# A change to a kernel

A Trainium2 kernel in Tile. Each change is traced through the code before it is run; then its result is given, and at the end why.

## The inputs

From the reference program:

~~~python
D_MODEL = 1024
BATCH = 1
SEQ = 256
DEPTH = 1
N_META = 16
MIX_WIDTH = D_MODEL
POOL_WIDTH = MIX_WIDTH // 2
POOL_WINDOWS = (2, 4, 8, 16)
N_POOL_GROUPS = 4
POOL_GROUP = POOL_WIDTH // N_POOL_GROUPS
GLA_HEADS = 4
GLA_VDIM = MIX_WIDTH - POOL_WIDTH
GLA_HEAD_V = GLA_VDIM // GLA_HEADS
GLA_KDIM = GLA_VDIM // 2
GLA_HEAD_K = GLA_KDIM // GLA_HEADS
GATE_RANK = 16
GATE_NORMALIZER = 16.0
CHUNK = 64
N_GROUPS = 4
EXPERTS_PER_GROUP = 4
N_EXPERTS = N_GROUPS * EXPERTS_PER_GROUP
TOP_K_IN_GROUP = 2
EXPERT_HIDDEN = D_MODEL // 4
EPS = 1e-6
IN_COLS = POOL_WIDTH + 2 * GLA_KDIM + 2 * GLA_VDIM + GATE_RANK
SPLIT_POINTS = (POOL_WIDTH,
                POOL_WIDTH + GLA_KDIM,
                POOL_WIDTH + 2 * GLA_KDIM,
                POOL_WIDTH + 2 * GLA_KDIM + GLA_VDIM,
                POOL_WIDTH + 2 * GLA_KDIM + 2 * GLA_VDIM)
DEPTH_2 = 2
GRID_W = 64
CTX_LEN = 256
HEAD_DIM = 64
MIX_WIDTH_2 = D_MODEL
A_HEADS = 6
A_KV = 2
A_WINDOW = 128
A_BLOCK = 128
def setup_inputs(seed=0):
    out = dict(first_inputs(seed))
    for name, value in second_inputs(seed + 1).items():
        if name != "x":
            out[name + "_2"] = value
    return out
def setup_inputs(seed=0):
    import zlib
    import numpy as np
    out = dict(_drawn_inputs(seed))
    spreads = {}
    factors = {'b_router_group': 6.407,
     'b_router_expert': 8.0,
     'b_ada_2': 2.781,
     'norm_ffn1_2': 8.0,
     'norm_mix_2': 8.0,
     'q_norm_glob_2': 8.0,
     'k_norm_glob_2': 8.0,
     'sink_win_2': 8.0,
     'rpb_nbr_2': 8.0,
     'norm_ffn2_2': 8.0,
     'norm_final_2': 2.821}
    for name, (base, spread) in spreads.items():
        noise = np.random.default_rng([zlib.crc32(name.encode()), seed]).standard_normal(out[name].shape)
        drawn = base * np.exp(spread * noise) if base else spread * noise
        out[name] = __import__('jax').numpy.asarray(drawn.astype(out[name].dtype))
    for name, factor in factors.items():
        out[name] = (out[name] * factor).astype(out[name].dtype)
    return out
~~~

## The kernel

This version passes the check below. Parts that the changes do not touch are left out, as marked.

~~~python
from collections import deque
import numpy as np
import concourse.bacc as bacc
import concourse.bass as bass
import concourse.tile as tile
from concourse import mybir
from concourse.bass_utils import run_bass_kernel_spmd
F32 = mybir.dt.float32
F32R = mybir.dt.float32r
I32 = mybir.dt.int32
AF = mybir.ActivationFunctionType
OP = mybir.AluOpType
AX = mybir.AxisListType
PSUM = bass.MemoryType.PSUM
P = 128
D = 1024
KD = D // P
T = 256
NM = 16
E = 16
FF = 2816
THIRDS = ((0, 8), (8, 8), (16, 6))
EPS = 1e-6
NH = 6
X = slice(0, 256)
C = slice(256, 512)
XC = slice(0, 512)
XM = slice(0, 272)
V_GAIN = 0
V_BADA = 80
V_BGATE = 224
V_GNW = 226
V_PSC = 227
V_QG = 231
V_KG = 233
V_SINK = 235
V_RB = 247
NV = 267
G_MIX, G_FFN, G_FIN, G_F1, G_M2, G_F2, G_OUT = 0, 1, 2, 3, 5, 7, 9
Q_TILES = [(0, 3), (1, 4), (2, 5), (6, 8), (7, 9), (10, 11), (12, 13), (14, 15)]
class Free:
    def __init__(self, tiles):
        self.q = deque(tiles)
        self.extra = deque()
        self.ids = set()
        self.limit = 0
    def lend(self, tiles, limit):
        self.extra = deque(tiles)
        self.ids = {id(t) for t in tiles}
        self.limit = limit
    def end(self):
        assert len(self.extra) == len(self.ids)
        self.lend([], 0)
    def has(self, i):
        return bool(self.q) or (i < self.limit and bool(self.extra))
    def get(self, i=None):
        if i is not None and i < self.limit and self.extra:
            return self.extra.popleft()
        return self.q.popleft()
    def put(self, t):
        (self.extra if id(t) in self.ids else self.q).append(t)
class Unit:
    def __init__(self, rhs, nk, epi, off=0):
        self.rhs, self.nk, self.epi, self.off = rhs, nk, epi, off
        self.bank = None
class Program:
    def __init__(self, tc, I, out):
        self.tc, self.nc, self.I, self.out = tc, tc.nc, I, out
        self.bg = []
    def tick(self):
        self.cols = 0
        self.now += 1.3
        self.pump()
        for g in list(self.bg):
            self.step(g)
    def work(self, cols):
        self.cols += cols
        if self.cols >= 3000:
            self.tick()
    def step(self, g):
        try:
            next(g)
            return True
        except StopIteration:
            if g in self.bg:
                self.bg.remove(g)
            return False
    def start(self, g):
        self.bg.append(g)
        return g
    def drain(self, g):
        self.until(lambda: g not in self.bg)
    def until(self, cond):
        n = 0
        while not cond():
            self.tick()
            n += 1
            assert n < 2000
    def need(self, free):
        self.until(lambda: free.q)
        return free.get()
    def take(self, free):
        while not free.q:
            yield
        return free.get()
    def take_n(self, n):
        while len(self.banks.q) < n:
            yield
        return [self.banks.get() for _ in range(n)]
    def plan(self, mains, adas=(), first=0):
        adas = list(adas)
        out = [("a", a) for a in adas[:first]]
        adas = adas[first:]
        done = 0
        for n, m in enumerate(mains):
            out.append(("m", m))
            upto = min(len(adas), len(adas) * (n + 1) // max(1, len(mains) - 12))
            out += [("a", a) for a in adas[done:upto]]
            done = upto
        return out
    def ada_units(self, l, ms):
        return [(l, m, k) for m in ms for k in range(KD)]
    def raw_src(self, e):
        kind, x = e
        if kind == "a":
            l, m, k = x
            return self.I["w_ada"][l, k * P:(k + 1) * P, m * D:(m + 1) * D], D
        return x
    def dma_ahead(self):
        while self.p_dma < len(self.order) and self.raws.has(self.p_dma):
            i = self.p_dma
            ap, n = self.raw_src(self.order[i])
            t = self.raws.get(i)
            dst = t[:, :n]
            if len(ap.shape) == 3:
                dst = dst.rearrange("p (k c) -> p k c", c=ap.shape[2])
            self.nc.sync.dma_start(dst, ap)
            self.t_dma = max(self.t_dma, self.now + 2.0) + 1.5 * n / 1024
            self.raw_of[i] = (t, self.t_dma)
            self.p_dma = i + 1
    def next_of(self, kind, i):
        while i < len(self.order) and self.order[i][0] != kind:
            i += 1
        return i
    def here(self, i):
        return i in self.raw_of and self.raw_of[i][1] <= self.now
    def emit_hi(self):
        i = self.p_hi
        n = self.raw_src(self.order[i])[1]
        hl = self.hls.get(i)
        self.nc.scalar.copy(hl[0][:, :n], self.raw_of[i][0][:, :n])
        self.hl_of[i] = hl
        self.p_hi = self.next_of("m", i + 1)
    def emit_lo(self):
        i = self.p_lo
        n = self.raw_src(self.order[i])[1]
        hi, lo = self.hl_of[i]
        raw = self.raw_of.pop(i)[0]
        self.nc.vector.tensor_sub(lo[:, :n], raw[:, :n], hi.bitcast(F32)[:, :n])
        self.raws.put(raw)
        self.p_lo = self.next_of("m", i + 1)
        self.ahead += 1
    def pump(self):
        self.dma_ahead()
        if self.here(self.p_ada):
            self.ada_mm()
        if self.hold and self.ahead > 1:
            return
        if self.p_lo < self.p_hi:
            self.emit_lo()
            self.dma_ahead()
        if self.here(self.p_hi) and self.hls.has(self.p_hi):
            self.emit_hi()
    def get(self):
        i = self.cur
        while self.p_lo <= i:
            self.dma_ahead()
            while i not in self.raw_of:
                self.ada_mm()
                self.dma_ahead()
            self.now = max(self.now, self.raw_of[i][1] + 1.0)
            if self.p_hi <= i:
                self.emit_hi()
            self.emit_lo()
        self.ahead -= 1
        self.cur = self.next_of("m", i + 1)
        return i
    def w(self, i, c):
        return [t.rearrange("p (k c) -> p k c", c=c) if t.shape[1] % c == 0
                else t[:, :t.shape[1] // c * c].rearrange("p (k c) -> p k c", c=c)
                for t in self.hl_of[i]]
    def done(self, i):
        self.hls.put(self.hl_of.pop(i))
    def mm(self, u, cols, ks=None, start=True, stop=True, parts="HhL"):
# ... lines 195 to 201 left out
        for k in ks:
            for j, (a, b) in enumerate(prods):
                nc.tensor.matmul(o, a[:, k, :], b[:, k, cols], start=start and k == ks[0] and j == 0,
                                 stop=stop and k == ks[-1] and j == len(prods) - 1, skip_group_check=True)
            self.work(len(prods) * n)
    def run(self, u, cols, ks=None):
        u.wi = self.get()
        if u.bank is None:
            u.bank = self.need(self.banks)
        self.mm(u, cols, ks)
        self.done(u.wi)
        u.epi(u, cols, True)
    def run_halves(self, us, before=None, after=None):
        for s, cols in ((1, C), (0, X)):
            if before:
                before(s)
            for n, u in enumerate(us):
                if s == 1:
                    u.wi = self.get()
                    u.bank = self.need(self.banks)
                lead = before and n < 2
                self.mm(u, cols, start=s == 1, parts="HL" if lead else "HhL", stop=not lead)
# ... lines 224 to 231 left out
            if after:
                after(s)
    def rsqrt(self, ssq, n, scale, parts=None):
        nc = self.nc
        v, y, t = self.small.get(), self.small.get(), self.small.get()
# ... lines 237 to 251 left out
    def gain(self, g, k):
        return self.vec[:, V_GAIN + 8 * g + k:V_GAIN + 8 * g + k + 1]
    def mod(self, l, m, s, k):
        return self.modT[:, l, m, s, k:k + 1]
    def square_in(self, k, cols, src=None):
        nc = self.nc
        src = self.h[:, k, cols] if src is None else src
        self.square_add()
        if k == 0:
            nc.scalar.square(self.ssq[:, cols], src)
            return
        t = self.tmps.get()
        nc.scalar.square(t[:, :cols.stop - cols.start], src)
        self.square = (t, cols)
    def square_add(self):
        if self.square:
            t, cols = self.square
            acc = self.ssq[:, cols]
            self.nc.vector.tensor_add(acc, acc, t[:, :cols.stop - cols.start])
            self.tmps.put(t)
            self.square = None
    def ssq_tiles(self, b, cols):
        src = [self.ssq[:, cols]]
        if self.square and self.square[1] == cols:
            t, _ = self.square
            src.append(t[:, :256])
            self.square = None
            self.tmps.put(t)
        for j in range(2):
            for n, a in enumerate(src):
                self.nc.tensor.matmul(b[:, j:j + 1], a[:, j * P:(j + 1) * P], self.ones, start=n == 0,
                                      stop=n == len(src) - 1)
    def bcast(self, b, c0, rs, j, n=P):
        self.nc.tensor.matmul(b[:, c0:c0 + n], rs[:n, j:j + 1].to_broadcast([n, P]), self.ident[:n, :n],
                              start=True, stop=True)
    def norm(self, cols, A, B=None, xn=None):
        nc = self.nc
        self.hold += 1
        yield
        b = yield from self.take(self.banks)
        self.ssq_tiles(b, cols)
        rs = self.rsqrt(b[:, 0:2], 2, 1.0 / D)
        self.banks.put(b)
        yield
        yield
        b = yield from self.take(self.banks)
        for j in range(2):
            self.bcast(b, j * P, rs, j)
# ... lines 300 to 303 left out
    def scaled(self, cols, A, B, bc, xn=None):
# ... lines 305 to 310 left out
        def first(k):
            tt, uh = slot(k), self.uH[:, k, cols]
            nc.vector.scalar_tensor_tensor(tt, self.h[:, k, cols], A(k), bc, op0=OP.mult, op1=OP.mult)
            if B is None:
                nc.scalar.copy(uh, tt)
            else:
                nc.scalar.activation(uh, tt, AF.Identity, bias=B(k))
        def second(k):
            tt, uh, ul = slot(k), self.uH[:, k, cols], self.uL[:, k, cols]
            if B is None:
                nc.vector.tensor_sub(ul, tt, uh.bitcast(F32))
            else:
                nc.vector.scalar_tensor_tensor(ul, tt, B(k), uh.bitcast(F32), op0=OP.add, op1=OP.subtract)
        for k in range(lead):
            first(k)
        yield
        for k in range(KD):
            second(k)
            if k + lead < KD:
                first(k + lead)
            if k % 2 == 1 and k < KD - 1:
                yield
        for t in ts:
            self.tmps.put(t)
    def ada_mm(self):
        nc = self.nc
        i = self.p_ada
        l, m, k = self.order[i][1]
        raw = self.raw_of.pop(i)[0]
        if k == 0:
            self.ada_bank = self.need(self.banks)
        for c in range(4):
            nc.tensor.matmul(self.ada_bank[32 * c:32 * c + 32, :256], self.cs[:, k, :],
                             raw[:, 256 * c:256 * (c + 1)], start=k == 0, stop=k == KD - 1)
        self.raws.put(raw)
        self.p_ada = self.next_of("a", i + 1)
        if k == KD - 1:
            self.start(self.ada_end(l, m, self.ada_bank))
    def ada_end(self, l, m, b):
        nc = self.nc
        t = self.adat
        nc.scalar.copy(t, b[:, :256])
        self.banks.put(b)
        yield
        yield
        yield
        b = yield from self.take(self.banks)
        for hh in range(2):
            nc.tensor.transpose(b[:, hh * P:(hh + 1) * P], t[:, hh * P:(hh + 1) * P], self.ident)
        yield
        bv = b[:, :256].rearrange("p (h c r) -> p r c h", h=2, c=4)
        o = V_BADA + (l * 9 + m) * 8
        for s in range(2):
            dst = self.modT[:, l, m, s, :]
            nc.vector.tensor_add(dst.rearrange("p (c h) -> p c h", h=2), bv[:, s],
                                 self.vec[:, o:o + 8].rearrange("p (c h) -> p c h", h=2))
            if m % 3 == 1:
                g = V_GAIN + 8 * ((G_F1, G_M2, G_F2)[m // 3] + l)
                nc.vector.scalar_tensor_tensor(dst, dst, 1.0, self.vec[:, g:g + 8], op0=OP.add, op1=OP.mult)
            elif m in (2, 8):
                nc.vector.tensor_scalar_mul(dst, dst, 0.5)
        self.banks.put(b)
        self.mod_done.add((l, m))
    def mod_ready(self, l, ms):
        self.until(lambda: all((l, m) in self.mod_done for m in ms))
    def ffn_plan(self, l, w):
        g, u, d = (self.I[f"w_ffn{w}_{n}"] for n in ("gate", "up", "down"))
        out = []
        for f0, nf in THIRDS:
            for f in range(f0, f0 + nf):
                out += [(g[l, f], D), (u[l, f], D)]
            out += [(d[l, m, :, f0:f0 + nf, :], nf * P) for m in range(KD)]
        return out
    def swiglu(self, g, f):
        nc = self.nc
        def epi(u, cols, last):
            t = self.tmps.get()
            tt = t[:, :cols.stop - cols.start]
            nc.scalar.activation(tt, g.bank[:, cols], AF.Silu)
            nc.vector.tensor_mul(tt, tt, u.bank[:, cols])
            self.split_out(self.hidH[:, f, cols], self.hidL[:, f, cols], tt)
            self.tmps.put(t)
            if last:
                self.banks.put(g.bank)
                self.banks.put(u.bank)
        return epi
    def residual(self, l, mi, m, square):
        nc = self.nc
        def epi(u, cols, last):
            for s, cc in ((1, C), (0, X)):
                if cc.start >= cols.start and cc.stop <= cols.stop:
                    h = self.h[:, m, cc]
                    nc.vector.scalar_tensor_tensor(h, u.bank[:, cc], self.mod(l, mi, s, m), h,
                                                   op0=OP.mult, op1=OP.add)
            if square:
                self.square_in(m, cols)
            if last:
                self.banks.put(u.bank)
        return epi
    def nop(self, u, cols, last):
        pass
    def ffn(self, l, w, both, before, after):
        mi = 2 if w == 1 else 8
        cols = XC if both else X
        hid = (self.hidH, self.hidL)
        uu = (self.uH, self.uL)
        for t, (f0, nf) in enumerate(THIRDS):
            gu = []
            for f in range(nf):
                g = Unit(uu, KD, self.nop)
                gu += [g, Unit(uu, KD, self.swiglu(g, f))]
            if t == 0:
                if both:
                    self.run_halves(gu[:NH], before=before)
                    gu = gu[NH:]
                else:
                    before(0)
            for u in gu:
                self.run(u, cols)
            last = t == len(THIRDS) - 1
            dn = [Unit(hid, nf, self.residual(l, mi, m, last)) for m in range(KD)]
            if last and both:
                for u in dn[:8 - NH]:
                    self.run(u, cols)
                self.run_halves(dn[8 - NH:], after=after)
            else:
                for u in dn:
                    self.run(u, cols)
                if last:
                    after(0)
    def mix_plan(self, l):
        I = self.I
        out = []
        for kind, a in self.mix_units(l):
            if kind == "vwg":
                out += [(I["w_v_wg"][l, a], D)]
            elif kind == "vc":
                out += [(I["w_v_c"][l, a], 768)]
            else:
                out += [(I["w_qk"][l, a], D)]
        return out + [(I["w_out2"][l, m], D) for m in range(KD)]
    def mix_units(self, l):
        q = lambda *ix: [("q", i) for i in ix]
        vc = [("vc", a) for a in range(4)]
        vwg = [("vwg", 0), ("vwg", 1)]
        if l == 0:
            return q(8, 0, 1, 2, 10, 11) + vwg + q(9, 3, 4) + vc + q(12, 5, 6, 7)
        return q(8, 10, 11, 12, 0, 1, 2) + vwg + q(9, 3, 4) + vc + q(5, 6, 7)
    def split_out(self, H, L, src, scale=1.0):
        nc = self.nc
        if scale == 1.0:
            nc.scalar.copy(H, src)
            nc.vector.tensor_sub(L, src, H.bitcast(F32))
        else:
            nc.scalar.activation(H, src, AF.Copy, scale=scale)
            nc.vector.scalar_tensor_tensor(L, src, scale, H.bitcast(F32), op0=OP.mult, op1=OP.subtract)
    def rope_tail(self, raw, H, L):
        nc = self.nc
        rh, rl = yield from self.take(self.ropes)
# ... lines 470 to 486 left out
    def qk_dst(self, i):
        return (self.hidH, self.hidL, i) if i < 8 else (self.kH, self.kL, i - 8)
# ... lines 489 to 491 left out
        def epi(u, cols, last):
            if cols.stop == 512:
                self.split_out(H[:, j, C], L[:, j, C], u.bank[:, C], sc)
            if cols.start == 0:
                self.start(tail(u))
        def tail(u):
            raw = yield from self.take(self.raw2)
            self.nc.scalar.activation(raw, u.bank[:, X], AF.Copy, scale=sc)
            self.banks.put(u.bank)
            yield from self.rope_tail(raw, H[:, j, X], L[:, j, X])
            self.raw2.put(raw)
            self.have.add(i)
        return epi
    def post_c(self, i):
        H, L, j = self.qk_dst(i)
        sc = 0.125 if i < 8 else 1.0
        def epi(u, cols, last):
            self.split_out(H[:, j, cols], L[:, j, cols], u.bank[:, cols], sc)
            if last:
                self.banks.put(u.bank)
                self.have.add(i)
        return epi
# ... lines 514 to 518 left out
        def epi(u, cols, last):
            self.start(tail(u, cols))
# ... lines 521 to 561 left out
    def v_units(self, name, ws, c0, width, per):
# ... lines 563 to 565 left out
        banks = [self.need(self.banks) for _ in range(2 if both else 4)]
# ... lines 567 to 580 left out
        for n, b in enumerate(banks):
            if both:
                s = b.rearrange("p (t c) -> p t c", t=2)
                H, L = (v[:, 2 * n:2 * n + 2, c0:c0 + width] for v in (self.vH, self.vL))
            else:
                s = b[:, :width]
                H, L = (v[:, n, c0:c0 + width] for v in (self.vH, self.vL))
# ... lines 588 to 590 left out
    def bias_load(self, src):
        for j in range(2):
            self.nc.gpsimd.dma_start(self.bias[:, j, X], src[:, j, :])
    def attention(self, l, items):
        nc = self.nc
        I = self.I
# ... lines 597 to 649 left out
        def soft2(it):
            st, n = it["st"], it["n"]
            if it["i"] < 3:
                nc.vector.tensor_add(st[:, 4:4 + n], st[:, 4:4 + n], st[:, 8:8 + n])
            nc.vector.reciprocal(st[:, 4:4 + n], st[:, 4:4 + n])
            for c in range(n):
                pj = it["P"][:, c, :] if n == 2 else it["P"][:, c // 2, 256 * (c % 2):256 * (c % 2) + 256]
                if c == 1 and n == 2:
                    nc.scalar.mul(pj, pj, st[:, 4 + c:5 + c])
                else:
                    nc.vector.tensor_scalar_mul(pj, pj, st[:, 4 + c:5 + c])
            self.small.put(st)
        def transposes(it):
            it["T"] = []
            for j in range(2):
                b = yield from self.take(self.banks)
                it["T"].append(b)
                for a in range(4):
                    src = it["P"][:, j, a * P:(a + 1) * P]
                    o = a if it["k"] == "x" else 2 * (a % 2) + a // 2
                    nc.tensor.transpose(b[:, o * P:(o + 1) * P], src, self.ident)
            self.probs.put(it["P"])
        def t_out(it):
            PH, PL = self.pt
            for j, b in enumerate(it["T"]):
                if it["k"] == "x":
                    H, L = (t.rearrange("p (k q) -> p k q", q=256)[:, :, j * P:(j + 1) * P] for t in (PH, PL))
                    s = b.rearrange("p (k q) -> p k q", q=P)
                else:
                    H, L = (t[:, 512 * j:512 * j + 512] for t in (PH, PL))
                    s = b
                self.split_out(H, L, s)
                self.banks.put(b)
        def values(it):
            i, r = it["i"], it["r"]
            vc = slice(0, 128) if i < 3 else slice(128, 256) if i < 5 else slice(256 + 128 * (i - 5), 384 + 128 * (i - 5))
            PH, PL = (t.rearrange("p (k q) -> p k q", q=256) for t in self.pt)
# ... lines 687 to 696 left out
        def v_out(it):
            i, b = it["i"], it["V"]
            for n, (rr, ks, dk) in enumerate(it["subs"]):
                rows = slice(64 * rr, 64 * rr + 64)
                cc = X if it["k"] == "x" else C
                self.split_out(self.hidH[rows, i, cc], self.hidL[rows, i, cc], b[rows, 256 * n:256 * n + 256])
            self.banks.put(b)
            self.y_left[i] -= 1
# ... lines 705 to 731 left out
        need = lambda i: [i, (8, 8, 8, 9, 9, 10, 11, 12)[i], "vwg" if i < 5 else "vc"]
# ... lines 733 to 748 left out
    def mix(self, l, before, after):
        both = l == 0
        uu = (self.uH, self.uL)
        self.have = set()
        self.bias_load(self.I["mask"])
        def qk(i):
            if i < 3 or i == 8:
                epi = self.post_a(i)
            elif i in (3, 4, 9):
                epi = self.post_b(l, i)
            else:
                epi = self.post_c(i)
            return Unit(uu, KD, epi)
        units = self.mix_units(l)
        nh = NH if both else 4
        self.run_halves([qk(i) for _, i in units[:nh]], before=before)
        att = self.attention(l, self.att_items(l))
        n = nh
        while n < len(units):
            kind, i = units[n]
            if kind == "vwg":
                self.raws.end()
                self.hls.end()
                self.v_units("vwg", 2, 0, 256, 4)
                n += 2
                self.start(att)
            elif kind == "vc":
                self.v_units("vc", 4, 256, 384, 2)
                n += 4
            else:
                self.run(qk(i), XC if both or i >= 8 else X)
                n += 1
        k1, k2 = (0, 1, 2, 3, 4), (5, 6, 7)
        self.until(lambda: all(self.y_left[i] == 0 for i in k1))
        y = (self.hidH, self.hidL)
        us = [Unit(y, KD, self.residual(l, 5, m, True)) for m in range(KD)]
        cols = XC if both else X
        for u in us[:4]:
            u.wi = self.get()
            u.bank = self.need(self.banks)
            self.mm(u, cols, k1, stop=False)
        self.drain(att)
        f = lambda v: v.rearrange("p a c -> p (a c)")
        self.hls.lend([self.pt] + [(f(self.vH)[:, 1024 * a:1024 * a + 1024], f(self.vL)[:, 1024 * a:1024 * a + 1024])
                                   for a in range(2)], self.mix_end[l])
        for u in us[:4]:
            self.mm(u, cols, k2, start=False)
            self.done(u.wi)
            u.epi(u, cols, True)
        if both:
            self.run_halves(us[4:], after=after)
        else:
            for u in us[4:]:
                self.run(u, X)
            after(0)
        self.hls.end()
    def block1_plan(self):
        I = self.I
        out = [(I["w_in1"][t], D) for t in range(17)]
        out += [(I["w_out1"][a, m], D) for a in range(2) for m in range(4)]
        gu = lambda e: [(I[f"w_expert_{n}"][e, f], D) for f in range(2) for n in ("gate", "up")]
        dn = lambda e: [(I["w_expert_down"][e, hf], D) for hf in range(2)]
        out += gu(0)
        for e in range(1, E):
            out += gu(e) + dn(e - 1)
        return out + dn(E - 1)
    def norm_mix(self):
        nc = self.nc
        hM = self.hM
        sqm = self.b1.tile([P, KD, NM], F32, name="sqm")
# ... lines 819 to 828 left out
        def parts(v):
            nc.vector.memset(v[:, 2:3], 1.0)
            nc.vector.tensor_scalar(v[:, :2], b[:, :2], 1.0 / D, EPS, op0=OP.mult, op1=OP.add)
            nc.vector.tensor_scalar(v[:NM, 2:3], b[:NM, 2:3], 1.0 / D, EPS, op0=OP.mult, op1=OP.add)
# ... lines 833 to 839 left out
        for k in range(KD):
            t = self.tmps.get()
            tt = t[:, XM]
            A = self.gain(G_MIX, k)
# ... lines 844 to 850 left out
    def pool_mix(self, g, ext):
# ... lines 852 to 871 left out
        H, L = self.hidH[:, g, X], self.hidL[:, g, X]
# ... lines 873 to 876 left out
    def gla(self):
        nc = self.nc
        t1 = lambda name, shape: self.b1.tile(shape, F32, name=name)
# ... lines 880 to 894 left out
        nc.scalar.activation(e, e, AF.Exp, scale=-1.0)
# ... lines 896 to 906 left out
        nc.scalar.activation(z, z, AF.Exp, scale=1.0 / 16)
# ... lines 908 to 957 left out
        S = t1("S", [P, 2, 4, 256])
# ... lines 959 to 1038 left out
    def router(self, xn):
# ... lines 1040 to 1046 left out
        t1 = lambda name, shape: self.b1.tile(shape, F32, name=name)
# ... lines 1048 to 1060 left out
        g = lg[:, :, 0:4]
        def argmax(dst, src, mx):
            nc.vector.tensor_reduce(mx, src, axis=AX.X, op=OP.max)
            nc.vector.tensor_tensor(dst, src, bc4(mx), op=OP.is_equal)
            nc.vector.tensor_mul(dst, dst, first)
            nc.vector.tensor_reduce(m2, dst, axis=AX.X, op=OP.max)
            nc.vector.tensor_tensor(dst, dst, bc4(m2), op=OP.is_equal)
# ... lines 1068 to 1080 left out
        nc.vector.tensor_reduce(m, es, axis=AX.X, op=OP.max)
        nc.vector.tensor_sub(es, es, bc4(m))
        nc.scalar.activation(es, es, AF.Exp)
        nc.vector.tensor_reduce(pg, eg, axis=AX.X, op=OP.add)
        nc.vector.reciprocal(pg, pg)
        yield
        nc.vector.tensor_reduce(m, es, axis=AX.X, op=OP.add)
# ... lines 1088 to 1175 left out
        bv = b[:, :4].rearrange("p (j a) -> p a j", a=2)
        r1 = self.rsqrt(bv[:, 0], 2, 1.0 / D)
        r12 = self.small.get()
        def parts(v):
            nc.vector.tensor_mul(v[:, :2], r1[:, :2], r1[:, :2])
            nc.vector.tensor_mul(v[:, :2], v[:, :2], bv[:, 1])
            nc.vector.tensor_scalar(v[:, :2], v[:, :2], 1.0 / D, EPS, op0=OP.mult, op1=OP.add)
# ... lines 1183 to 1197 left out
    def final_scale(self, b):
        for k in range(KD):
            h = self.h[:, k, X]
            self.nc.vector.scalar_tensor_tensor(h, h, self.gain(G_FIN, k), b[:, C], op0=OP.mult, op1=OP.mult)
            if k % 2 == 1:
                yield
        self.banks.put(b)
    def block1(self):
        nc, I = self.nc, self.I
        t1 = lambda name, shape, dt=F32: self.b1.tile(shape, dt, name=name)
# ... lines 1208 to 1227 left out
        uu = (self.uH, self.uL)
        def ev(name, dst, n, scale=1.0, parts=P):
            def epi(u, cols, last):
                if scale == 1.0:
                    nc.scalar.copy(dst, u.bank[:parts, cols])
                else:
                    nc.scalar.activation(dst, u.bank[:parts, cols], AF.Copy, scale=scale)
                self.banks.put(u.bank)
                self.b1have.add(name)
            return epi
        def ev_pool(g):
            def epi(u, cols, last):
                nc.scalar.copy(exts[g][:, 16:272], u.bank[:, X])
                nc.scalar.copy(exts[g][:, 0:16], u.bank[:, 256:272])
                self.banks.put(u.bank)
                self.start(self.pool_mix(g, exts[g]))
            return epi
# ... lines 1245 to 1279 left out
    def block1_moe(self, fx, norm_c):
        nc, I = self.nc, self.I
        t1 = lambda name, shape: fx.tile(shape, F32, name=name)
        self.b1 = fx
        self.wr = t1("wr", [P, KD, 20])
        nc.gpsimd.dma_start(self.wr, I["wr"])
        self.first4 = t1("first4", [P, 4])
        for j in range(4):
            nc.vector.memset(self.first4[:, j:j + 1], float(4 - j))
        self.w2 = t1("w2", [P, KD, 2])
        nc.vector.memset(self.w2[:, :, 0], 1.0)
        gf = self.vec[:, V_GAIN + 8 * G_FIN:V_GAIN + 8 * G_FIN + 8]
        nc.vector.tensor_mul(self.w2[:, :, 1], gf, gf)
        self.xn = t1("xn", [P, KD, 256])
        self.drain(self.start(self.norm(X, lambda k: self.gain(G_FFN, k), xn=self.xn)))
        self.sqf = self.xn
        self.wA = self.wAt
        def after(mp, b):
            h = self.h[:, 2 * mp:2 * mp + 2, X]
            nc.vector.tensor_add(h, h, b.rearrange("p (m t) -> p m t", m=2))
            nc.scalar.square(self.sqf[:, 2 * mp:2 * mp + 2, :], h)
        def mod_in():
            self.mod_ready(0, (0, 1, 2))
            gf = self.vec[:, V_GAIN + 8 * G_FIN:V_GAIN + 8 * G_FIN + 8]
            nc.vector.tensor_mul(self.wA, gf, self.modT[:, 0, 1, 0, :])
            for k in range(KD):
                self.square_in(k, C)
            norm_c()
        self.moe({11: mod_in}, after)
        return self.start(self.moe_end(lambda k: self.mod(0, 0, 0, k)))
    def build(self):
        tc, nc, I = self.tc, self.nc, self.I
        b1 = self.block1_plan()
        order = self.plan(b1[:37], self.ada_units(0, (0, 1, 2)), first=0) + self.plan(b1[37:])
        order += self.plan(self.ffn_plan(0, 1), self.ada_units(0, range(3, 9)))
        limits = [len(order)]
        self.mix_v = [len(order) + NH]
        order += self.plan(self.mix_plan(0))
        self.mix_end = [len(order)]
        order += self.plan(self.ffn_plan(0, 2), self.ada_units(1, (0, 1, 2)))
        order += self.plan(self.ffn_plan(1, 1), self.ada_units(1, range(3, 9)))
        limits.append(len(order))
        self.mix_v.append(len(order) + 4)
        order += self.plan(self.mix_plan(1))
        self.mix_end.append(len(order))
        order += self.plan(self.ffn_plan(1, 2))
        limits.append(len(order))
        self.order = order
        self.p_dma = 0
        self.cur = self.p_hi = self.p_lo = self.next_of("m", 0)
        self.p_ada = self.next_of("a", 0)
        self.now = self.t_dma = 0.0
        self.cols = self.hold = self.ahead = 0
        self.raw_of, self.hl_of = {}, {}
        self.mod_done = set()
        with tc.tile_pool(name="main", bufs=1) as mp, tc.tile_pool(name="ps", bufs=1, space=PSUM) as ps, \
                tc.manual_schedule():
            t = lambda name, shape, dt=F32: mp.tile(shape, dt, name=name)
            self.banks = Free([ps.tile([P, 512], F32, name=f"bank{i}") for i in range(8)])
            self.h = t("h", [P, KD, 512])
            self.vec = t("vec", [P, NV])
            self.ident = t("ident", [P, P])
            cv = t("cv", [P, KD, 2])
            nc.scalar.dma_start(cv, I["cvec"])
            for k in range(0, KD, 2):
                nc.sync.dma_start(self.h[:, k:k + 2, X], I["xT"][:, k:k + 2, :])
            nc.scalar.dma_start(self.ident, I["ident"])
            nc.scalar.dma_start(self.vec, I["vecs"])
            self.uH, self.uL = t("uH", [P, KD, 512], F32R), t("uL", [P, KD, 512], F32R)
            self.hidH, self.hidL = t("hidH", [P, KD, 512], F32R), t("hidL", [P, KD, 512], F32R)
            self.raws = Free([t(f"raw{i}", [P, 1024]) for i in range(3)])
            self.hls = Free([(t(f"hi{i}", [P, 1024], F32R), t(f"lo{i}", [P, 1024], F32R)) for i in range(4)])
            self.tmps = Free([t(f"tmp{i}", [P, 512]) for i in range(4)])
            self.square = None
            self.ssq = t("ssq", [P, 512])
            self.small = Free([t(f"sm{i}", [P, 16]) for i in range(8)])
            self.ones = t("ones", [P, 1])
            nc.vector.memset(self.ones, 1.0)
            self.cs = t("cs", [P, KD, 32])
            nc.vector.memset(self.cs, 0.0)
            nc.scalar.activation(self.cs[:, :, 0:2], cv, AF.Silu)
            self.nsink = t("nsink", [P, 12])
            nc.vector.tensor_scalar_mul(self.nsink, self.vec[:, V_SINK:V_SINK + 12], -1.0)
            self.modT = t("modT", [P, 2, 9, 2, KD])
            self.wAt = t("wA", [P, KD])
            normgen = {}
            both = (1, 0)
            def mod_norm(l, part, streams):
                def after(s):
                    self.mod_ready(l, (3 * part, 3 * part + 1, 3 * part + 2))
                    cols = (X, C)[s]
                    normgen[s] = self.start(self.norm(cols, lambda k: self.mod(l, 3 * part + 1, s, k),
                                                      lambda k: self.mod(l, 3 * part, s, k)))
                return after
            def before(s):
                self.drain(normgen[s])
            pool = lambda name: tc.tile_pool(name=name, bufs=1, reuse_waits="tile")
            def extra(fx, limit, n=4, hl=4):
                self.adat = fx.tile([P, 256], F32, name="adat")
                self.raws.lend([fx.tile([P, 1024], F32, name=f"xraw{i}") for i in range(n)], limit)
                self.hls.lend([(fx.tile([P, 1024], F32R, name=f"xhi{i}"), fx.tile([P, 1024], F32R, name=f"xlo{i}"))
                               for i in range(hl)], limit)
            def extra_end():
                self.raws.end()
                self.hls.end()
            def mix(l, after):
                with pool(f"mix{l}") as mx:
                    t = lambda name, shape, dt=F32: mx.tile(shape, dt, name=name)
                    self.kH, self.kL = t("kH", [P, 5, 512], F32R), t("kL", [P, 5, 512], F32R)
                    self.vH, self.vL = t("vH", [P, 4, 640], F32R), t("vL", [P, 4, 640], F32R)
                    self.probs = Free([t(f"probs{i}", [P, 2, 512]) for i in range(2)])
                    self.pt = (t("ptH", [P, 1024], F32R), t("ptL", [P, 1024], F32R))
                    self.bias = t("bias", [P, 2, 512])
                    self.raw2 = Free([t(f"raw2{i}", [P, 256]) for i in range(4)])
                    self.ropes = Free([(t("rh", [P, 256], F32R), t("rl", [P, 256], F32R))])
                    self.rot = t("rot", [P, P], F32R)
                    rot32 = self.raw2.q[0][:, :P]
                    self.cos, self.sin = t("cos", [P, 256]), t("sin", [P, 256])
                    self.ind = t("ind", [P, 2])
                    for d, n in ((rot32, "rot"), (self.cos, "cos"), (self.sin, "sin"), (self.ind, "ind")):
                        nc.gpsimd.dma_start(d, I[n])
                    nc.gpsimd.tensor_copy(self.rot, rot32)
                    nc.gpsimd.memset(self.bias[:, :, C], 0.0)
                    f = lambda v: v.rearrange("p a c -> p (a c)")
                    self.raws.lend([f(p) for p in self.probs.q], self.mix_v[l])
                    self.hls.lend([self.pt] + [(f(self.vH)[:, 1024 * a:1024 * a + 1024],
                                                f(self.vL)[:, 1024 * a:1024 * a + 1024]) for a in range(2)],
                                  self.mix_v[l])
                    self.mix(l, before, after)
            with pool("b1") as self.b1:
                nc.gpsimd.dma_start(self.h[:, :, C], I["ctxT"])
                limit0 = [i for i, e in enumerate(order) if e[0] == "m"][25]
                extra(self.b1, limit0, hl=0)
                self.block1()
                while self.p_ada < limit0:
                    self.ada_mm()
                extra_end()
            with pool("fx0") as fx:
                extra(fx, limits[0])
                normgen[0] = self.block1_moe(fx, lambda: mod_norm(0, 0, both)(1))
                self.ffn(0, 1, True, before, mod_norm(0, 1, both))
                extra_end()
            mix(0, mod_norm(0, 2, both))
            with pool("fx1") as fx:
                extra(fx, limits[1])
                self.ffn(0, 2, True, before, mod_norm(1, 0, both))
                self.ffn(1, 1, True, before, mod_norm(1, 1, both))
                extra_end()
            mix(1, mod_norm(1, 2, (0,)))
            with pool("fx2") as fx:
                extra(fx, limits[2])
                self.ffn(1, 2, False, before, lambda s: None)
                extra_end()
                self.final(fx.tile([P, KD, 256], F32, name="o"))
    def final(self, out):
# ... lines 1435 to 1441 left out
        for k in range(KD):
            o = out[:, k, :]
            nc.vector.scalar_tensor_tensor(o, self.h[:, k, X], self.gain(G_OUT, k), b2[:, X],
                                           op0=OP.mult, op1=OP.mult)
            nc.sync.dma_start(self.out[:, k, :], o)
def tiles_mkc(w):
    *b, k, m = w.shape
    n = len(b)
    v = w.reshape(*b, k // P, P, m // P, P)
    return np.ascontiguousarray(v.transpose(*range(n), n + 2, n + 1, n, n + 3))
def fm(v):
    return v.reshape(-1, P).T
def constants():
    f = np.float32
    t = np.arange(T)
    inv = (f(10000.0) ** (-np.arange(16, dtype=f) / f(16))).astype(f)
    ang = np.concatenate([(t // 64).astype(f)[:, None] * inv, (t % 64).astype(f)[:, None] * inv], axis=-1)
    cos = np.tile(np.cos(ang).astype(f).T, (4, 1))
    sin = np.tile(np.sin(ang).astype(f).T, (4, 1))
# ... lines 1461 to 1473 left out
    causal = ((s // 64 == c // 64) & (s <= c)).astype(np.int32)
    return dict(cos=cos, sin=sin, rot=rot, ind=ind, mask=mask, causal=causal, ident=np.eye(P, dtype=f))
def nbr_index():
    q, k = np.arange(T)[:, None], np.arange(T)[None, :]
    dr = k // 64 - q // 64 + 7
    qc, kc = q % 64, k % 64
    lo = np.clip(qc - 8, 0, 48)
    ok = (kc >= lo) & (kc < lo + 16)
    idx = np.where(ok, dr * 31 + (kc - qc + 15), 15 * 31)
    return idx.reshape(2, P, T).transpose(1, 0, 2)
def kernel(**a):
    a = {k: np.asarray(v) for k, v in a.items()}
    ins = constants()
    ins["xT"] = np.ascontiguousarray(a["x"][0].T.reshape(KD, P, T).transpose(1, 0, 2))
    ins["ctxT"] = np.ascontiguousarray(a["ctx_2"][0].T.reshape(KD, P, T).transpose(1, 0, 2))
    ins["meta"] = np.ascontiguousarray(a["meta_tokens"].T.reshape(KD, P, NM).transpose(1, 0, 2))
    ins["cvec"] = np.ascontiguousarray(np.stack([fm(a["c_2"][0]), fm(a["c_ctx_2"])], axis=-1))
    gains = [a["norm_mix_w"][0], a["norm_ffn_w"][0], a["final_norm_w"], a["norm_ffn1_2"][0], a["norm_ffn1_2"][1],
             a["norm_mix_2"][0], a["norm_mix_2"][1], a["norm_ffn2_2"][0], a["norm_ffn2_2"][1], a["norm_final_2"]]
    heads2 = lambda v: np.concatenate([v, v]).reshape(P, 1)
    vecs = [fm(g) for g in gains] + [fm(a["b_ada_2"][l]) for l in range(2)]
    vecs += [fm(a["b_gate"][0]), fm(a["gla_norm_w"][0]), fm(a["pool_scale"][0])]
    vecs += [heads2(a["q_norm_glob_2"][l]) for l in range(2)] + [heads2(a["k_norm_glob_2"][l]) for l in range(2)]
    row = np.concatenate([a["sink_win_2"][0], a["sink_win_2"][1], a["b_router_group"][0], a["b_router_expert"][0]])
    vecs += [np.broadcast_to(row, (P, row.size))]
    ins["vecs"] = np.ascontiguousarray(np.concatenate(vecs, axis=1))
    assert ins["vecs"].shape == (P, NV)
    w = a["w_in"][0]
    pad = np.zeros((D, P - NM), w.dtype)
    w = np.concatenate([w[:, 2048:], pad, w[:, 768:1024], w[:, 512:768], w[:, 1024:1536], w[:, :512],
                        w[:, 1536:2048]], axis=1)
    ins["w_in1"] = tiles_mkc(w)
    ins["w_out1"] = np.ascontiguousarray(a["w_out"][0].reshape(2, 4, P, 4, 256).transpose(0, 3, 2, 1, 4))
    ins["w_gate_up"] = np.ascontiguousarray(a["w_gate_up"][0])
    ins["pool_w"] = np.ascontiguousarray(a["pool_w"][0].transpose(1, 0, 2))
    wr = np.concatenate([a["w_router_group"][0], a["w_router_expert"][0]], axis=1)
    ins["wr"] = np.ascontiguousarray(wr.reshape(KD, P, 20).transpose(1, 0, 2))
    ins["w_expert_gate"] = tiles_mkc(a["w_expert_gate"][0])
    ins["w_expert_up"] = tiles_mkc(a["w_expert_up"][0])
    ins["w_expert_down"] = np.ascontiguousarray(
        a["w_expert_down"][0].reshape(E, 2, P, 2, 512).transpose(0, 3, 2, 1, 4))
    ins["w_ada"] = a["w_ada_2"]
    for n in (1, 2):
        for m in ("gate", "up", "down"):
            ins[f"w_ffn{n}_{m}"] = tiles_mkc(a[f"w_ffn{n}_{m}_2"])
    w = a["w_in_2"]
    hc = lambda n: np.arange(64 * n, 64 * n + 64)
    order = [hc(h) for pair in Q_TILES for h in pair]
    kw, kg, kn = 1024, 1024 + 256, 1024 + 512
    order += [np.arange(kw, kw + 128), np.arange(kg, kg + 128), np.arange(kn, kn + 384)]
    ins["w_qk"] = tiles_mkc(w[:, :, np.concatenate(order)])
    vwg = np.concatenate([w[:, :, kw + 128:kw + 256], w[:, :, kg + 128:kg + 256]], axis=2)
    ins["w_v_wg"] = np.ascontiguousarray(vwg.reshape(2, 2, 4, P, 256).transpose(0, 1, 3, 2, 4))
    vn = w[:, :, kn + 384:kn + 768]
    ins["w_v_c"] = np.ascontiguousarray(vn.reshape(2, 4, 2, P, 384).transpose(0, 1, 3, 2, 4))
    rows = np.concatenate([hc(h) for pair in Q_TILES for h in pair])
    ins["w_out2"] = tiles_mkc(a["w_out_2"][:, rows, :])
    rpb = a["rpb_nbr_2"].reshape(2, 6, 15 * 31)
    rpb = np.concatenate([rpb, np.full((2, 6, 1), -1e30, rpb.dtype)], axis=2)
    ins["bias"] = np.ascontiguousarray(rpb[:, :, nbr_index()])
    nc = bacc.Bacc("TRN2", target_bir_lowering=False, num_devices=1)
    aps = {k: nc.dram_tensor(f"in_{k}_dram", v.shape, mybir.dt.from_np(v.dtype), kind="ExternalInput").ap()
           for k, v in ins.items()}
    out = nc.dram_tensor("out_dram", (P, KD, T), F32, kind="ExternalOutput").ap()
    with tile.TileContext(nc) as tc:
        Program(tc, aps, out).build()
    res = run_bass_kernel_spmd(nc, [{f"in_{k}_dram": v for k, v in ins.items()}], core_ids=[0])
    o = res.results[0]["out_dram"]
    return np.ascontiguousarray(o.transpose(1, 0, 2).reshape(D, T).T)[None]
~~~

## The check

Each version is built for the chip and then run in the instruction-level simulator with its race detector on. The run must end, and the outputs must be finite and agree with the reference within bounds. A version can fail by a data race, a semaphore race, a deadlock, NaN or inf, wrong values, a read of memory that it has not written, or a refusal by the build. The simulator fills memory that was never written with NaN and refuses most reads of bytes that still belong to an earlier tile. Tile gives a tile its slot at its first write; tiles of one tag take their slots in the order in which the code first writes them, while other ready work may be reordered; a deadlock over slots is found when the kernel is built.

## Change 1, to the kernel above

~~~diff
--- before.py
+++ after.py
@@ -7,6 +7,7 @@
 from concourse.bass_utils import run_bass_kernel_spmd
 F32 = mybir.dt.float32
 F32R = mybir.dt.float32r
+BF16 = mybir.dt.bfloat16
 I32 = mybir.dt.int32
 AF = mybir.ActivationFunctionType
 OP = mybir.AluOpType
@@ -124,7 +125,7 @@
         kind, x = e
         if kind == "a":
             l, m, k = x
-            return self.I["w_ada"][l, k * P:(k + 1) * P, m * D:(m + 1) * D], D
+            return self.I["w_ada"][l, m * KD + k], D
         return x
     def dma_ahead(self):
         while self.p_dma < len(self.order) and self.raws.has(self.p_dma):
@@ -162,10 +163,10 @@
         self.ahead += 1
     def pump(self):
         self.dma_ahead()
-        if self.here(self.p_ada):
-            self.ada_mm()
         if self.hold and self.ahead > 1:
             return
+        if self.p_ada < self.ada_to and self.here(self.p_ada):
+            self.ada_next()
         if self.p_lo < self.p_hi:
             self.emit_lo()
             self.dma_ahead()
@@ -176,7 +177,7 @@
         while self.p_lo <= i:
             self.dma_ahead()
             while i not in self.raw_of:
-                self.ada_mm()
+                self.ada_next()
                 self.dma_ahead()
             self.now = max(self.now, self.raw_of[i][1] + 1.0)
             if self.p_hi <= i:
@@ -332,45 +333,34 @@
                 yield
         for t in ts:
             self.tmps.put(t)
-    def ada_mm(self):
+    def ada_next(self):
         nc = self.nc
         i = self.p_ada
         l, m, k = self.order[i][1]
         raw = self.raw_of.pop(i)[0]
-        if k == 0:
-            self.ada_bank = self.need(self.banks)
-        for c in range(4):
-            nc.tensor.matmul(self.ada_bank[32 * c:32 * c + 32, :256], self.cs[:, k, :],
-                             raw[:, 256 * c:256 * (c + 1)], start=k == 0, stop=k == KD - 1)
+        o = V_BADA + (l * 9 + m) * 8 + k
+        for s in range(2):
+            nc.vector.tensor_tensor_reduce(out=self.scrap, in0=raw, in1=self.cs[:, s, :], scale=1.0,
+                                           scalar=self.vec[:, o:o + 1], op0=OP.mult, op1=OP.add,
+                                           accum_out=self.mod(l, m, s, k))
         self.raws.put(raw)
         self.p_ada = self.next_of("a", i + 1)
-        if k == KD - 1:
-            self.start(self.ada_end(l, m, self.ada_bank))
-    def ada_end(self, l, m, b):
-        nc = self.nc
-        t = self.adat
-        nc.scalar.copy(t, b[:, :256])
-        self.banks.put(b)
-        yield
-        yield
-        yield
-        b = yield from self.take(self.banks)
-        for hh in range(2):
-            nc.tensor.transpose(b[:, hh * P:(hh + 1) * P], t[:, hh * P:(hh + 1) * P], self.ident)
-        yield
-        bv = b[:, :256].rearrange("p (h c r) -> p r c h", h=2, c=4)
-        o = V_BADA + (l * 9 + m) * 8
+        if k < KD - 1:
+            return
         for s in range(2):
             dst = self.modT[:, l, m, s, :]
-            nc.vector.tensor_add(dst.rearrange("p (c h) -> p c h", h=2), bv[:, s],
-                                 self.vec[:, o:o + 8].rearrange("p (c h) -> p c h", h=2))
             if m % 3 == 1:
                 g = V_GAIN + 8 * ((G_F1, G_M2, G_F2)[m // 3] + l)
                 nc.vector.scalar_tensor_tensor(dst, dst, 1.0, self.vec[:, g:g + 8], op0=OP.add, op1=OP.mult)
             elif m in (2, 8):
                 nc.vector.tensor_scalar_mul(dst, dst, 0.5)
-        self.banks.put(b)
         self.mod_done.add((l, m))
+    def silu_c(self, pool, limit):
+        self.ada_to = limit
+        self.cs = pool.tile([P, 2, D], F32, name="cs")
+        self.scrap = pool.tile([P, D], BF16, name="scrap")
+        self.nc.scalar.dma_start(self.cs, self.I["cvec"])
+        self.nc.scalar.activation(self.cs, self.cs, AF.Silu)
     def mod_ready(self, l, ms):
         self.until(lambda: all((l, m) in self.mod_done for m in ms))
     def ffn_plan(self, l, w):
@@ -1339,8 +1329,6 @@
             self.h = t("h", [P, KD, 512])
             self.vec = t("vec", [P, NV])
             self.ident = t("ident", [P, P])
-            cv = t("cv", [P, KD, 2])
-            nc.scalar.dma_start(cv, I["cvec"])
             for k in range(0, KD, 2):
                 nc.sync.dma_start(self.h[:, k:k + 2, X], I["xT"][:, k:k + 2, :])
             nc.scalar.dma_start(self.ident, I["ident"])
@@ -1355,9 +1343,6 @@
             self.small = Free([t(f"sm{i}", [P, 16]) for i in range(8)])
             self.ones = t("ones", [P, 1])
             nc.vector.memset(self.ones, 1.0)
-            self.cs = t("cs", [P, KD, 32])
-            nc.vector.memset(self.cs, 0.0)
-            nc.scalar.activation(self.cs[:, :, 0:2], cv, AF.Silu)
             self.nsink = t("nsink", [P, 12])
             nc.vector.tensor_scalar_mul(self.nsink, self.vec[:, V_SINK:V_SINK + 12], -1.0)
             self.modT = t("modT", [P, 2, 9, 2, KD])
@@ -1375,7 +1360,6 @@
                 self.drain(normgen[s])
             pool = lambda name: tc.tile_pool(name=name, bufs=1, reuse_waits="tile")
             def extra(fx, limit, n=4, hl=4):
-                self.adat = fx.tile([P, 256], F32, name="adat")
                 self.raws.lend([fx.tile([P, 1024], F32, name=f"xraw{i}") for i in range(n)], limit)
                 self.hls.lend([(fx.tile([P, 1024], F32R, name=f"xhi{i}"), fx.tile([P, 1024], F32R, name=f"xlo{i}"))
                                for i in range(hl)], limit)
@@ -1409,19 +1393,22 @@
             with pool("b1") as self.b1:
                 nc.gpsimd.dma_start(self.h[:, :, C], I["ctxT"])
                 limit0 = [i for i, e in enumerate(order) if e[0] == "m"][25]
-                extra(self.b1, limit0, hl=0)
+                extra(self.b1, limit0, n=2, hl=0)
+                self.silu_c(self.b1, limit0)
                 self.block1()
                 while self.p_ada < limit0:
-                    self.ada_mm()
+                    self.ada_next()
                 extra_end()
             with pool("fx0") as fx:
                 extra(fx, limits[0])
+                self.silu_c(fx, limits[0])
                 normgen[0] = self.block1_moe(fx, lambda: mod_norm(0, 0, both)(1))
                 self.ffn(0, 1, True, before, mod_norm(0, 1, both))
                 extra_end()
             mix(0, mod_norm(0, 2, both))
             with pool("fx1") as fx:
                 extra(fx, limits[1])
+                self.silu_c(fx, limits[1])
                 self.ffn(0, 2, True, before, mod_norm(1, 0, both))
                 self.ffn(1, 1, True, before, mod_norm(1, 1, both))
                 extra_end()
@@ -1487,7 +1474,7 @@
     ins["xT"] = np.ascontiguousarray(a["x"][0].T.reshape(KD, P, T).transpose(1, 0, 2))
     ins["ctxT"] = np.ascontiguousarray(a["ctx_2"][0].T.reshape(KD, P, T).transpose(1, 0, 2))
     ins["meta"] = np.ascontiguousarray(a["meta_tokens"].T.reshape(KD, P, NM).transpose(1, 0, 2))
-    ins["cvec"] = np.ascontiguousarray(np.stack([fm(a["c_2"][0]), fm(a["c_ctx_2"])], axis=-1))
+    ins["cvec"] = np.ascontiguousarray(np.broadcast_to(np.stack([a["c_2"][0], a["c_ctx_2"]]), (P, 2, D)))
     gains = [a["norm_mix_w"][0], a["norm_ffn_w"][0], a["final_norm_w"], a["norm_ffn1_2"][0], a["norm_ffn1_2"][1],
              a["norm_mix_2"][0], a["norm_mix_2"][1], a["norm_ffn2_2"][0], a["norm_ffn2_2"][1], a["norm_final_2"]]
     heads2 = lambda v: np.concatenate([v, v]).reshape(P, 1)
@@ -1512,7 +1499,7 @@
     ins["w_expert_up"] = tiles_mkc(a["w_expert_up"][0])
     ins["w_expert_down"] = np.ascontiguousarray(
         a["w_expert_down"][0].reshape(E, 2, P, 2, 512).transpose(0, 3, 2, 1, 4))
-    ins["w_ada"] = a["w_ada_2"]
+    ins["w_ada"] = np.ascontiguousarray(a["w_ada_2"].transpose(0, 2, 1).reshape(2, 9 * KD, P, D))
     for n in (1, 2):
         for m in ("gate", "up", "down"):
             ins[f"w_ffn{n}_{m}"] = tiles_mkc(a[f"w_ffn{n}_{m}_2"])
~~~

### Trace

1. The diff in order.
- `BF16` is defined.
- `raw_src` indexes `w_ada` as `[l, m*KD + k]`.
- `pump` puts the ada step after the `hold` return and behind `p_ada < ada_to`. `get` calls `ada_next`.
- `ada_mm` (PE, one bank) and `ada_end` (ACT copy, transposes, `adat`) go. `ada_next` issues two Vector `tensor_tensor_reduce` per raw tile, with output `scrap`, inputs `raw` and `cs[:, s, :]`, and accumulator `modT[:, l, m, s, k]`.
- `silu_c` allocates `cs` [128,2,1024] F32 and `scrap` [128,1024] BF16 in the open pool, then loads and activates `cs`.
- `cv`, the main `cs` and `adat` go. In `b1`, `n` drops from 4 to 2.
- `silu_c` is called in `b1`, `fx0` and `fx1`. The host changes `cvec` and `w_ada`.

2. Does the host layout match the new contraction? `a["w_ada_2"].transpose(0, 2, 1)` is (2, 9216, 1024), reshaped to (2, 72, 128, 1024). Entry `[l, m*8+k]`, row p, is output column m*1024 + k*128 + p over all 1024 inputs. First: m=0, k=0 gives columns 0..127. Middle: m=4, k=3 gives 4480..4607. Last: m=8, k=7 gives 9088..9215, block 71 of 72. The reduction runs over the free axis, where `cs` holds the whole vector on every partition. The result is feature k*128+p of `modT[..., k]`, as `mod` reads it.

3. Bias and gain. `o = V_BADA + (l*9+m)*8 + k` picks one column. `fm(a["b_ada_2"][l])` has 72 columns, column m*8+k holding that same feature. Last: 80 + 17*8 + 7 = 223, just below `V_BGATE` = 224. The old full-row add is replaced by the `scalar` start value, so the bias enters once if `scalar` seeds the sum; its name beside `op1=OP.add` says so, and the builder's text is not printed. The gain step still runs once, after k=7, on eight columns written by the eight preceding calls.

4. Is the stream order of `cvec` kept? `np.stack([c_2[0], c_ctx_2])` puts c at s=0 and the context at s=1, as the old last axis did. `fm` would have tolerated a (1, D) context vector, and the new stack needs (D,). The drawing code is left out, so the shape is not visible; the old code indexes `c_2` with `[0]` and leaves `c_ctx_2` bare, which fits (D,).

5. Operands of the new instruction. Both tensors are F32 in SBUF and start at partition 0, so no two SBUF inputs sit in different quadrants. The Trainium skill says Vector computes in fp32; only the discarded elementwise output is BF16, while `accum_out` is F32. A builder check for low-precision accumulation would have a BF16 `out` to look at, but the sum itself goes to F32. The bias is a [P,1] pointer scalar. No PSUM is involved. Whether the builder objects to the BF16 output cannot be settled from the printed lines.

6. Who writes `cs` before its first read? `self.nc.scalar.dma_start(self.cs, ...)`, then the in-place Silu, both traced in `silu_c` before `block1`, `block1_moe` or `ffn` can pump. The DMA's completion and the Silu's result are ordered by Tile through tile accesses. `scrap` is only written. Consecutive writes to it are on Vector, and Tile tracks that write-after-write. `modT` readers come after `mod_ready` in trace order, and the accumulator is an operand that Tile can see.

7. Can `cs` be used after its pool closes? In `mix(0)`, `ada_to` is `limits[0]`. `dma_ahead` may fetch ada tiles of the `fx1` section into the permanent raws, but their index exceeds `limits[0]`, so `pump` leaves them. Does `get` bypass that guard? It calls `ada_next` only while tile i is absent. Mix plans contain no ada entries, and DMA is in order, so main i precedes those ada tiles. In `fx1` the names are rebound before any consumption. In `fx2`, `p_ada` is `len(order)`, above `ada_to`.

8. Are all ada entries of `fx0` consumed inside it? `ffn_plan` has 8*4+8 + 8*4+8 + 6*4... = 2*22 + 3*8 = 68 mains. The 48 ada units spread over the first 56, leaving 12 mains. A full unit is 3*8*512 = 12288 columns, about four ticks, each allowing one ada step. The hold delays this only while a norm is in progress with `ahead > 1`. The final norm starts after the C halves of the last six units, well past entry 56.

9. `b1` with five raws. The plan gives m0, m1, a0, m2, a1, ..., m24, a23, m25, so `limit0` = 49. The closing loop has no `dma_ahead`; can a23 (index 48) be missing? Getting m24 (index 47) calls `emit_lo`, which returns a raw tile, and later ticks call `dma_ahead`, for which 48 < 49. It is loaded. Afterwards both lent tiles are back, since indices 49 and up use only `q`. `raws.end()` holds.

10. Can the moved `hold` check lock `mod_ready`? `until` ticks, and each tick steps the norm generators, which end and presumably lower `hold` in the omitted tail. The norm needs a bank, and ada no longer takes any. In `get`, all raws full means every held entry is an ada entry below i, so `raw_of.pop(p_ada)` finds its key.

11. Space. `b1`: before, 16384 + 1024 plus main `cs` 1024 and `cv` 64 = 18496. Now 8192 + 8192 + 2048 = 18432, which is 64 less. `fx0` grows. Main in bytes: h 16384, vec 992, ident 512, u 32768, hid 32768, raws 12288, hls 32768, tmps 8192, ssq 2048, small 512, ones/nsink/modT/wA 1280, total 140512. Printed `fx0`: 16384 + 32768 + 8192 + 2048 + 640 + 32 + 64 + 8192 = 68320. Together 208832 against about 208 KiB, leaving about 4160 for omitted router and MoE tiles. The visible router shapes are tens to hundreds of bytes, but the full total cannot be formed. `fx1` needs 140512 + 59392 = 199904, which fits.

12. Name collision. `cs` in `b1` would share a slot if an omitted `t1("cs", ...)` existed; none is printed.

13. Removed waits: the bank handoffs PE to ACT and PE to Vector go with their bank. The raw tile's release now waits on Vector reads, which Tile tracks before the next DMA.

14. Weighing. No printed line yields a race, a stale read or a wrong index. The riskiest access is `cs` across pools, closed by `self.p_ada < self.ada_to`. The remaining risk is a build refusal, from `fx0` space or the BF16 `out`. The forecast is a pass.

Verdict before the run: it passes the check (chance of passing: 77 in 100).

### Result

The version passed the check.

## Why change 1 passed

A near version deadlocked:

~~~text
DeadlockException: Deadlock detected!
  line 1524, in kernel: with tile.TileContext(nc) as tc:
~~~

From that version to this one:

~~~diff
--- before.py
+++ after.py
@@ -166,5 +166,5 @@
         if self.hold and self.ahead > 1:
             return
-        if self.here(self.p_ada):
+        if self.p_ada < self.ada_to and self.here(self.p_ada):
             self.ada_next()
         if self.p_lo < self.p_hi:
@@ -356,5 +356,6 @@
                 nc.vector.tensor_scalar_mul(dst, dst, 0.5)
         self.mod_done.add((l, m))
-    def silu_c(self, pool):
+    def silu_c(self, pool, limit):
+        self.ada_to = limit
         self.cs = pool.tile([P, 2, D], F32, name="cs")
         self.scrap = pool.tile([P, D], BF16, name="scrap")
@@ -1394,5 +1395,5 @@
                 limit0 = [i for i, e in enumerate(order) if e[0] == "m"][25]
                 extra(self.b1, limit0, n=2, hl=0)
-                self.silu_c(self.b1)
+                self.silu_c(self.b1, limit0)
                 self.block1()
                 while self.p_ada < limit0:
@@ -1401,5 +1402,5 @@
             with pool("fx0") as fx:
                 extra(fx, limits[0])
-                self.silu_c(fx)
+                self.silu_c(fx, limits[0])
                 normgen[0] = self.block1_moe(fx, lambda: mod_norm(0, 0, both)(1))
                 self.ffn(0, 1, True, before, mod_norm(0, 1, both))
@@ -1408,5 +1409,5 @@
             with pool("fx1") as fx:
                 extra(fx, limits[1])
-                self.silu_c(fx)
+                self.silu_c(fx, limits[1])
                 self.ffn(0, 2, True, before, mod_norm(1, 0, both))
                 self.ffn(1, 1, True, before, mod_norm(1, 1, both))
~~~

The place most likely to break is `mix(0)`. `cs` and `scrap` now live in `fx0`, which is closed by then, while prefetch runs on. `mix_plan(0)` has 27 entries. In the `fx1` section the first ada entry follows three mains (24*3//56 = 1), so it sits at `limits[0]` + 30. Near the end of the mix, `dma_ahead` can load it into a permanent raw tile. The guard `self.p_ada < self.ada_to`, with `ada_to` = `limits[0]`, leaves it there until `silu_c(fx, limits[1])` has rebound both names.

The near version lacked only this limit. Its `pump` would call `ada_next` during the mix, reading the old `cs` and writing the old `scrap`. Mix tiles overlay that space and wait for the old tiles' last use. That use stands in the Vector queue behind work needing mix tiles, which closes a cycle. "Deadlock detected!" at `TileContext` fits. The message names no pair, so the exact cycle is likely, not shown. It is found at build, so no program reaches a chip.

The rule comes from the code and the message: under `tc.manual_schedule()`, a pool's tile must not have its last use in an engine's queue behind work needing its successors' space. In the original kernel `cs` stood in the `main` pool, so early ada matmuls were harmless.

The trace in hindsight. The forecast was right. Step 7 decided it, finding both the prefetch across pools and the guard.
Step 8 is false in "8*4+8 + 8*4+8 + 6*4...": the thirds hold 24, 24 and 20 entries. Its total of 68 is right.
Step 11 is false in "vec 992": `NV` = 267 gives 1068 bytes, 1088 padded. On the trace's padded basis main is 140608, the sum 208928, and about 4,000 remain, not 4160; the `fx1` total becomes 200000, not 199904.
The pass settles `fx0` space, the BF16 `out`, the bias seed, the `c_ctx_2` shape and any `cs` name clash. Steps 3, 4, 5, 10, 11 and 12 rested partly on unprinted lines or builder behaviour.

To carry over. When an operand of prefetched background work moves from a long-lived pool into phase pools, check that every path starting that work is bounded by the phase's last index, including phases between the pools.
